# A change to a kernel

A Trainium2 kernel in Tile. Each change is traced through the code before it is run; then its result is given, and at the end why.

## The inputs

From the reference program:

~~~python
D_MODEL = 1024
BATCH = 1
SEQ = 2048
DEPTH = 1
CHUNK = 64
D_MIX = D_MODEL
HEAD_DIM = 64
ATT_WIDTH = 3 * D_MIX // 8
ATT_HEADS = ATT_WIDTH // HEAD_DIM
ATT_PAST_CHUNKS = 8
ATT_BAND = (ATT_PAST_CHUNKS + 1) * CHUNK
REL_CLIP = 128
ML_WIDTH = 3 * D_MIX // 8
ML_HEADS = ML_WIDTH // HEAD_DIM
CONV_WIDTH = 4
GLA_WIDTH = D_MIX - ATT_WIDTH - ML_WIDTH
GLA_HEADS = 4
GLA_DV = GLA_WIDTH // GLA_HEADS
GLA_DK = GLA_DV // 2
GLA_KW = GLA_HEADS * GLA_DK
GLA_RANK = 16
GLA_TAU = 16.0
IN_SPLITS = (ATT_WIDTH, ATT_WIDTH, ATT_WIDTH, ATT_WIDTH,
             ML_WIDTH, ML_WIDTH, ML_WIDTH, ML_WIDTH, ML_HEADS, ML_HEADS, ML_WIDTH,
             GLA_KW, GLA_KW, GLA_WIDTH, GLA_RANK, GLA_WIDTH)
D_IN = sum(IN_SPLITS)
EPS = 1e-6
NEG = -1e30
kernel_name = "hymba_chunk_attn_mlstm_gla_trunk"
_drawn_inputs = setup_inputs
def setup_inputs(seed: int = 0) -> dict:
    key = jax.random.key(seed)
    ks = jax.random.split(key, 12)
    f32 = jnp.float32
    x = jax.random.normal(ks[0], (BATCH, SEQ, D_MODEL), f32)
    norm_g = 1.0 + 0.1 * jax.random.normal(ks[1], (DEPTH, D_MODEL), f32)
    w_in = jax.random.normal(ks[2], (DEPTH, D_MODEL, D_IN), f32) * D_MODEL ** -0.5
    f_bias = jnp.broadcast_to(jnp.linspace(3.0, 6.0, ML_HEADS, dtype=f32), (DEPTH, ML_HEADS))
    i_bias = 0.1 * jax.random.normal(ks[3], (DEPTH, ML_HEADS), f32)
    b_gates = jnp.concatenate([i_bias, f_bias + 0.1 * jax.random.normal(ks[4], (DEPTH, ML_HEADS), f32)], axis=-1)
    conv_w = jax.random.normal(ks[5], (DEPTH, CONV_WIDTH, 2 * ML_WIDTH), f32) * CONV_WIDTH ** -0.5
    w_alpha = jax.random.normal(ks[6], (DEPTH, GLA_RANK, GLA_KW), f32) * GLA_RANK ** -0.5
    b_alpha = 0.1 * jax.random.normal(ks[7], (DEPTH, GLA_KW), f32)
    rel_bias = 0.1 * jax.random.normal(ks[8], (DEPTH, ATT_HEADS, 2 * REL_CLIP + 1), f32)
    ml_norm_g = 1.0 + 0.1 * jax.random.normal(ks[9], (DEPTH, ML_WIDTH), f32)
    gla_norm_g = 1.0 + 0.1 * jax.random.normal(ks[10], (DEPTH, GLA_WIDTH), f32)
    k_out, k_fin = jax.random.split(ks[11])
    w_out = jax.random.normal(k_out, (DEPTH, D_MIX, D_MODEL), f32) * D_MIX ** -0.5
    final_g = 1.0 + 0.1 * jax.random.normal(k_fin, (D_MODEL,), f32)
    return {"x": x, "norm_g": norm_g, "w_in": w_in, "b_gates": b_gates, "conv_w": conv_w,
            "w_alpha": w_alpha, "b_alpha": b_alpha, "rel_bias": rel_bias, "ml_norm_g": ml_norm_g,
            "gla_norm_g": gla_norm_g, "w_out": w_out, "final_g": final_g}
def setup_inputs(seed=0):
    import zlib
    import numpy as np
    out = dict(_drawn_inputs(seed))
    spreads = {}
    factors = {'b_alpha': 4.268, 'rel_bias': 22.3, 'ml_norm_g': 3.071}
    for name, (base, spread) in spreads.items():
        noise = np.random.default_rng([zlib.crc32(name.encode()), seed]).standard_normal(out[name].shape)
        drawn = base * np.exp(spread * noise) if base else spread * noise
        out[name] = __import__('jax').numpy.asarray(drawn.astype(out[name].dtype))
    for name, factor in factors.items():
        out[name] = (out[name] * factor).astype(out[name].dtype)
    return out
~~~

## The kernel

This version passes the check below. Parts that the changes do not touch are left out, as marked.

~~~python
from contextlib import ExitStack, nullcontext
import concourse.bass as bass
import concourse.tile as tile
from concourse import mybir
from concourse.masks import make_identity
from concourse._compat import with_exitstack
FP32 = mybir.dt.float32
FR = mybir.dt.float32r
AF = mybir.ActivationFunctionType
ALU = mybir.AluOpType
AX = mybir.AxisListType
PSUM = bass.MemoryType.PSUM
DRAM = bass.MemoryType.DRAM
P = 128
D = 1024
KT = D // P
QT = 512
ST = 256
L = 128
NC = QT // L
AH, MH, GH = 6, 6, 4
EPS = 1e-6
NEG = -1e30
AHEAD = 1500
G0 = 96
LO_POOL = (3, 7)
LO_ORDER = (0, 1, 2, 3, 5, 6, 4, 7)
class Flow:
    def __init__(self):
        self.t = 0.0
        self.chains = {}
        self.idle = []
    def start(self, name, gen):
        assert name not in self.chains, name
        self.chains[name] = [gen, self.t]
    def step(self, name):
        c = self.chains[name]
        try:
            pe, gap = next(c[0])
        except StopIteration:
            del self.chains[name]
            return
        self.t += pe
        c[1] = self.t + gap
    def piece(self, us):
        self.t += us
        for n in list(self.chains):
            if n in self.chains and self.chains[n][1] <= self.t:
                self.step(n)
    def need(self, name):
        while name in self.chains:
            n = min(self.chains, key=lambda m: self.chains[m][1])
            if self.chains[n][1] > self.t:
                self.idle.append((name, n, self.chains[n][1] - self.t))
                self.t = self.chains[n][1]
            self.step(n)
    finish = need
def run_all(gen):
    for _ in gen:
        pass
# ... lines 61 to 77 left out
def f32(ap):
    return ap.bitcast(FP32)
@with_exitstack
def trunk_kernel(ctx: ExitStack, tc: tile.TileContext, xT, x, w_f, w_t, w_o, w_gates, norm_g, conv_w,
                 gate_sel, one_row, bias, ml_g, gla_g, final_g, out):
    nc = tc.nc
    S = x.shape[0]
    NQ = S // QT
    dram = ctx.enter_context(tc.tile_pool(name="dram", bufs=1, space=DRAM))
    const = ctx.enter_context(tc.tile_pool(name="const", bufs=1))
    q_d = dram.tile([AH // 2, 2, P, S], FP32, name="q_d")
    k_d = dram.tile([AH, 2, 64, S], FP32, name="k_d")
    v_d = dram.tile([AH, P, S // P, P], FP32, name="v_d")
    nm_d = dram.tile([NQ, MH, QT], FP32, name="nm_d")
    il_d = dram.tile([NQ, MH, NC], FP32, name="il_d")
    ga_d = dram.tile([P, 3, S], FP32, name="ga_d")
    y_d = dram.tile([NQ, P, KT, QT], FP32, name="y_d")
    bt = const.tile([P, AH, 256], FP32, name="bt")
    early0 = ctx.enter_context(tc.tile_pool(name="early0", bufs=1))
    ident = const.tile([P, P], FP32, name="ident")
    make_identity(nc, ident)
    ones = const.tile([P, P], FP32, name="ones")
    nc.vector.memset(ones, 1.0)
    mhalf = const.tile([P, 16], FP32, name="mhalf")
    nc.vector.memset(mhalf, -0.5)
    turn = {"n": 0}
    def other():
        turn["n"] += 1
        return nc.gpsimd if turn["n"] % 3 == 0 else nc.vector
    ctx.enter_context(tc.manual_schedule(engines={mybir.EngineType.PE}))
    flow = Flow()
    psum_i = ctx.enter_context(tc.tile_pool(name="psum_i", bufs=2, space=PSUM))
    pg_ = ctx.enter_context(ExitStack())
    wring = pg_.enter_context(tc.tile_pool(name="wring", bufs=5))
    wraws = pg_.enter_context(tc.tile_pool(name="wraws", bufs=3))
    xs = pg_.enter_context(tc.tile_pool(name="xs", bufs=KT))
    ev = pg_.enter_context(tc.tile_pool(name="ev", bufs=2))
    with ExitStack() as pa_:
        psum = pa_.enter_context(tc.tile_pool(name="psum", bufs=1, space=PSUM))
        xraws = pa_.enter_context(tc.tile_pool(name="xraws", bufs=4, side="right"))
        gpool = pa_.enter_context(tc.tile_pool(name="gpool", bufs=5, side="right"))
        big = pa_.enter_context(tc.tile_pool(name="big", bufs=2, side="right"))
        one = pa_.enter_context(tc.tile_pool(name="one", bufs=1, side="right"))
        def bank(tag, n=1):
            return (psum_i if tag == "ip" else psum).tile([P, 512], FP32, name=tag, bufs=n)
        warm = bank("pw")
        for _ in range(14):
            nc.tensor.matmul(warm[:, 0:P], ones, ones, start=True, stop=True)
        def d_tile():
            return big.tile([P, 6, L], FP32, name="dd", bufs=2)
        ng = one.tile([P, KT], FP32, name="ng")
        cw = one.tile([P, 6, 4], FP32, name="cw")
        wg = one.tile([P, KT, 32], FP32, name="wg")
        nc.gpsimd.memset(wg, 0.0)
        onerow = one.tile([P, 1], FP32, name="onerow")
        gsel = one.tile([P, P + 64], FP32, name="gsel")
        zero6 = one.tile([P, 1], FP32, name="zero6")[G0:G0 + MH]
        nc.vector.memset(zero6, 0.0)
        mlg = one.tile([P, 3], FP32, name="mlg")
        rows = one.tile([P, QT], FP32, name="rows")
        nc.gpsimd.memset(rows, 0.0)
        Cbd = one.tile([P, 3, 130], FP32, name="Cbd")
        nc.gpsimd.memset(Cbd, 0.0)
        cap = one.tile([P, L], FP32, name="cap")
        nc.gpsimd.memset(cap, 0.0)
        nc.gpsimd.affine_select(out=cap, in_=cap, pattern=[[1, L]], compare_op=ALU.is_ge, fill=NEG, base=0, channel_multiplier=-1)
        rst16 = one.tile([P, ST], FP32, name="rst16")
        nc.vector.memset(rst16, 1.0)
        nc.vector.memset(rst16.rearrange("p (b i) -> p b i", i=16)[:, :, 0:1], 0.0)
        hsel = one.tile([P, 4], FP32, name="hsel")
        hs4 = one.tile([P, 4, 32], FP32, name="hs4")
        nc.vector.memset(hs4, 0.0)
        msk = one.tile([P, 8, 16], FP32, name="msk")
# ... lines 151 to 160 left out
        glg = one.tile([P, 2], FP32, name="glg")
        Kt = one.tile([P, 7, P], FP32, name="Kt")
        nc.gpsimd.memset(Kt, 0.0)
        Qb = one.tile([P, 8, 4, 16], FP32, name="Qb")
        nc.gpsimd.memset(Qb, 0.0)
        NP = 4
        prd = one.tile([P, NP, ST], FP32, name="prd")
        nc.gpsimd.memset(prd, 0.0)
        st = {"zb": None, "m": zero6, "S": None, "B": None}
        def g_tile(shape):
            return gpool.tile(shape, FP32, name="g")
        def load_consts():
            nc.sync.dma_start(cw, conv_w)
            nc.sync.dma_start(mlg, ml_g)
            nc.vector.tensor_scalar(mlg, mlg, 0.25, None, op0=ALU.mult)
            nc.sync.dma_start(glg, gla_g)
            nc.vector.tensor_scalar(glg, glg, 0.5, None, op0=ALU.mult)
        def w_tile(k):
            return wring.tile([P, 2 * D], FR, name="w").rearrange("p (k l n) -> p k l n", k=k, l=2)
        early_w = []
        def load_w(src, k):
            if early_w:
                return early_w.pop(0)
            w = w_tile(k)
            with tc.high_priority(offset=AHEAD):
                raw = wraws.tile([P, D], FP32, name="wraw")
                nc.sync.dma_start(raw, src)
                rv = raw.rearrange("p (k n) -> p k n", k=k)
                nc.scalar.copy(w[:, :, 0, :], rv)
                other().tensor_tensor(w[:, :, 1, :], rv, f32(w[:, :, 0, :]), op=ALU.subtract)
            return w
        def proj_g(name, X, out_, per, w=None):
            if w is None:
                w = load_w(w_f[_F.index(name)], KT)
            ps = bank("ip", 2)
            for k in range(KT):
                nc.tensor.matmul(ps, w[:, k, 0, :], X[k][:, 0, :], start=(k == 0), stop=False)
                nc.tensor.matmul(ps, w[:, k, 0, :], X[k][:, 1, :], start=False, stop=False)
                nc.tensor.matmul(ps, w[:, k, 1, :], X[k][:, 0, :], start=False, stop=(k == KT - 1))
                if k % per == per - 1:
                    yield
            out_.append(ps)
        def proj_f(name, X):
            out_ = []
            for _ in proj_g(name, X, out_, 4):
                flow.piece(12 * 0.227)
            return out_[0]
# ... lines 208 to 221 left out
        def log_sigmoid(pairs):
            for dst, src, ab in pairs:
                nc.scalar.activation(ab, src, AF.Abs)
                nc.vector.tensor_scalar(dst, src, 0.0, None, op0=ALU.min)
                nc.scalar.activation(ab, ab, AF.Exp, scale=-1.0)
            for dst, src, ab in pairs:
                nc.scalar.activation(ab, ab, AF.Ln, bias=1.0)
                nc.vector.tensor_tensor(dst, dst, ab, op=ALU.subtract)
        def prep_x(q):
            t0 = q * QT
            rs = big.tile([P, NC], FP32, name="rs")
            for tt in range(NC):
                xt = xraws.tile([P, D], FP32, name="xraw")
                tc.keep_in_program_order(nc.sync.dma_start(xt, x[t0 + tt * P:t0 + (tt + 1) * P, :]))
                nc.scalar.activation(xt, xt, AF.Square, accum_out=rs[:, tt:tt + 1])
            nc.vector.tensor_scalar(rs, rs, 1.0 / D, EPS, op0=ALU.mult, op1=ALU.add)
            nc.gpsimd.tensor_tensor(rs, rs, mhalf[:, 0:NC], op=ALU.pow)
            dg = g_tile([P, NC, P])
            for tt in range(NC):
                nc.vector.tensor_scalar(dg[:, tt, :], ident, rs[:, tt:tt + 1], None, op0=ALU.mult)
            return dg
        def prep(q, R, dg):
            t0 = q * QT
            while "gla_in" in flow.chains:
                yield 0.0, 1.0
            rb = bank("pw")
            nc.tensor.matmul(rb, ones, dg.rearrange("p a t -> p (a t)"), start=True, stop=True)
            rbs = g_tile([P, QT])
            nc.scalar.copy(rbs, rb)
            raws = []
            for g in range(4):
                raw = xraws.tile([P, 2, QT], FP32, name="xraw")
                nc.sync.dma_start(raw, xT[:, 2 * g:2 * g + 2, t0:t0 + QT])
                for j in range(2):
                    k = 2 * g + j
                    nc.vector.scalar_tensor_tensor(raw[:, j, :], raw[:, j, :], ng[:, k:k + 1], rbs, op0=ALU.mult, op1=ALU.mult)
                raws.append(raw)
            yield 0.9, 8.0
            gp = bank("pw")
            for g in range(4):
                for j in range(2):
                    k = 2 * g + j
                    nc.tensor.matmul(gp[32 * (k % 4):32 * (k % 4) + 32, :], wg[:, k, :], raws[g][:, j, :],
                                     start=(k < 4), stop=(k >= 4), skip_group_check=True)
                if g % 2 == 1:
                    yield 2.0, 2.0
            g1 = g_tile([P, QT])
            nc.scalar.activation(g1, gp, AF.Identity, bias=onerow)
            R["raws"], R["g1"] = raws, g1
        def prep_first():
            pin = tc.keep_in_program_order
            raws = []
            with tc.high_priority(offset=2 * AHEAD):
                pin(nc.sync.dma_start(ng, norm_g))
                for g in range(4):
                    raw = xraws.tile([P, 2, QT], FP32, name="xraw")
                    pin(nc.sync.dma_start(raw, xT[:, 2 * g:2 * g + 2, 0:QT]))
                    raws.append(raw)
                qk0 = big.tile([P, 6, QT], FP32, name="qk", bufs=1)
                gg0 = big.tile([P, 2, QT], FP32, name="gg", bufs=1)
                halves = [t.rearrange("p a t -> p (a t)") for t in (qk0[:, 0:2], qk0[:, 2:4], qk0[:, 4:6], gg0)]
                ws = []
                for n in ("gq", "gk"):
                    raw = wraws.tile([P, D], FP32, name="wraw")
# ... lines 286 to 294 left out
                def hi(w):
                    pin(nc.scalar.copy(w[0][:, :, 0, :], w[1]))
                def lo(eng, w):
                    return pin(eng.tensor_tensor(w[0][:, :, 1, :], w[1], f32(w[0][:, :, 0, :]), op=ALU.subtract))
                sqs = [big.tile([P, NC, 256], FP32, name="vg", bufs=1).rearrange("p c (a d) -> p (c a d)", a=2),
                       big.tile([P, 2, QT], FP32, name="zg", bufs=1).rearrange("p a t -> p (a t)")]
# ... lines 301 to 311 left out
                rs = big.tile([P, NC], FP32, name="rs")
# ... lines 313 to 325 left out
                X = [xs.tile([P, 2, QT], FR, name="x") for _ in range(KT)]
# ... lines 327 to 338 left out
            z = big.tile([P, 2, QT], FP32, name="zg", bufs=1)
# ... lines 340 to 362 left out
            with tc.high_priority(offset=AHEAD):
                hi(wt[3])
                last[1] = lo(nc.vector, wt[3]).ins
            load_consts()
            flow.t += 11.0
            early_w.extend(w for w, _ in wt)
            return g1, X, z
        def split_x(raws):
            X = []
            with tc.high_priority(offset=AHEAD):
                for g in range(4):
                    for j in range(2):
                        xk = xs.tile([P, 2, QT], FR, name="x")
                        nc.scalar.copy(xk[:, 0, :], raws[g][:, j, :])
                        other().tensor_tensor(xk[:, 1, :], raws[g][:, j, :], f32(xk[:, 0, :]), op=ALU.subtract)
                        X.append(xk)
            return X
        def gates(q, g1, R):
            t0 = q * QT
            pb = bank("pw")
            nc.tensor.matmul(pb[0:64], gsel[:, P:P + 64], g1, start=True, stop=True)
            gi = g_tile([P, QT])[G0:G0 + MH]
            fm = g_tile([P, QT])[G0:G0 + MH]
            nc.vector.tensor_copy(gi, pb[32:32 + MH])
            nc.scalar.copy(fm, pb[0:MH])
            yield 0.9, 3.0
            pa = bank("pw")
            nc.tensor.matmul(pa, gsel[:, 0:P], g1, start=True, stop=True)
            ls = big.tile([P, QT], FP32, name="ls", bufs=1)
            log_sigmoid([(ls, pa, g_tile([P, QT])), (fm, fm, g_tile([P, QT])[G0:G0 + MH])])
            R["ls"] = ls
            mr = g_tile([P, QT])[G0:G0 + MH]
            nc.vector.tensor_tensor_scan(mr, fm, gi, st["m"], op0=ALU.add, op1=ALU.max)
            bc = g_tile([P, QT])[G0:G0 + MH]
            for c in range(NC):
                cs = slice(c * L, (c + 1) * L)
                nc.vector.tensor_tensor_scan(bc[:, cs], ones[G0:G0 + MH], fm[:, cs], 0.0, op0=ALU.mult, op1=ALU.add)
            c4 = lambda t: t.rearrange("p (c t) -> p c t", t=L)
            nm = bc
            gb_ = gi
            nc.vector.tensor_tensor(gb_, gi, bc, op=ALU.subtract)
            nc.scalar.copy(rows[0:MH], gb_)
            nc.scalar.activation(rows[64:64 + MH], mr, AF.Exp, scale=-1.0)
            nc.vector.tensor_tensor(nm, bc, mr, op=ALU.subtract)
            nc.sync.dma_start(nm_d[q], nm)
            nc.vector.tensor_tensor(c4(gb_), c4(gb_), c4(nm)[:, :, L - 1:L].broadcast_to([MH, NC, L]), op=ALU.add)
            nc.scalar.activation(rows[32:32 + MH], gb_, AF.Exp)
            iw = rows[G0:G0 + MH]
            nc.vector.tensor_tensor(iw[:, 0:L], nm[:, 0:L], st["m"].broadcast_to([MH, L]), op=ALU.add)
            nc.vector.tensor_tensor(c4(iw)[:, 1:NC], c4(nm)[:, 1:NC], c4(mr)[:, 0:NC - 1, L - 1:L].broadcast_to([MH, NC - 1, L]),
                                    op=ALU.add)
            nc.scalar.activation(iw, iw, AF.Exp)
            ml = big.tile([P, 1], FP32, name="ml")[G0:G0 + MH]
            nc.vector.tensor_copy(ml, mr[:, QT - 1:QT])
            st["m"] = ml
            il = iw.rearrange("p (c t) -> p c t", t=L)[:, :, L - 1]
            nc.sync.dma_start(il_d[q], il)
            iwl = big.tile([P, MH, NC], FP32, name="iwl")
            nc.sync.dma_start(iwl, il_d[q].partition_broadcast(P))
            yield 0.9, 22.0
            rt_ps = bank("pw")
            for c in range(NC):
                nc.tensor.transpose(out=rt_ps[:, c * P:(c + 1) * P], in_=rows[:, c * L:(c + 1) * L], identity=ident)
            rt = big.tile([P, NC, 4, MH], FP32, name="rt")
            nc.vector.tensor_copy(rt, rt_ps.rearrange("p (c r e) -> p c r e", c=NC, r=4)[:, :, :, 0:MH])
            R["rt"] = rt
            R["iwl"] = iwl
            yield 0.5, 1.0
        def sig_tile(ps):
            th = ev.tile([P, QT], FP32, name="e")
            with tc.high_priority(offset=AHEAD):
                nc.scalar.activation(th, ps, AF.Tanh, scale=0.5)
            return th
        def silu_tile(ps):
            th = sig_tile(ps)
            with tc.high_priority(offset=AHEAD):
                nc.vector.scalar_tensor_tensor(th, th, 1.0, ps, op0=ALU.add, op1=ALU.mult)
            return th
        def proj_v(X):
            vg = big.tile([P, NC, 256], FP32, name="vg", bufs=1)
            vs = []
            def evac1(tt, ps):
                v = ev.tile([P, AH, 2, 64], FR, name="hl")
                v5 = v.rearrange("p (a b) l d -> p a b l d", b=2)
                pv4 = ps[:, 0:384].rearrange("p (a b d) -> p a b d", b=2, d=64)
                nc.scalar.copy(vg[:, tt, P:2 * P], ps[:, 384:512])
                for b in range(2):
                    nc.scalar.copy(v5[:, :, b, b, :], pv4[:, :, b, :])
                    nc.vector.tensor_tensor(v5[:, :, b, 1 - b, :], pv4[:, :, b, :], f32(v5[:, :, b, b, :]), op=ALU.subtract)
                t0 = st["q"] * QT + tt * P
                nc.sync.dma_start(v_d[:, :, t0 // P, :].rearrange("h t d -> t h d"), f32(v).rearrange("p h l d -> p h (l d)"))
            def evac0(tt, ps):
                v = big.tile([P, 6, 65], FP32, name="v", bufs=NC)
                vs.append(v)
                nc.scalar.activation(v[:, :, 0:64], ps[:, 0:384].rearrange("p (h d) -> p h d", h=6), AF.Copy, scale=1.0 / 32)
                nc.gpsimd.memset(v[:, :, 64:65], 1.0 / 32)
                nc.scalar.copy(vg[:, tt, 0:P], ps[:, 384:512])
# ... lines 460 to 463 left out
        def proj_z(X):
            z = big.tile([P, 2, QT], FP32, name="zg", bufs=1)
            pq = proj_f("gq", X)
            with tc.high_priority(offset=AHEAD):
                nc.scalar.activation(z[:, 0, :], pq, AF.Copy, scale=32.0 ** -0.5)
            pk = proj_f("gk", X)
            with tc.high_priority(offset=AHEAD):
                nc.scalar.copy(z[:, 1, :], pk)
            return z
        def proj_gg(X):
            gg = big.tile([P, 2, QT], FP32, name="gg", bufs=1)
            for b in range(2):
                ps = proj_f(f"gg{b}", X)
                th = silu_tile(ps)
                nc.gpsimd.tensor_scalar(gg[:, b, :], th, glg[:, b:b + 1], None, op0=ALU.mult)
            return gg
        def proj_m(X):
            qk = big.tile([P, 6, QT], FP32, name="qk", bufs=1)
            tail = big.tile([P, 6, 3], FP32, name="tail")
            for b in range(6):
                ps = proj_f(("mq" if b < 3 else "mk") + str(b % 3), X)
                zb = big.tile([P, 3 + QT], FP32, name="u", bufs=1)
                with tc.high_priority(offset=AHEAD):
                    nc.scalar.copy(zb[:, 3:], ps)
                if st["zb"] is None:
                    nc.gpsimd.memset(zb[:, 0:3], 0.0)
                else:
                    nc.gpsimd.tensor_copy(zb[:, 0:3], st["zb"][:, b, :])
                nc.gpsimd.tensor_copy(tail[:, b, :], zb[:, QT:QT + 3])
                acc = qk[:, b, :]
                nc.scalar.activation(acc, zb[:, 0:QT], AF.Copy, scale=cw[:, b, 0:1])
                for i in range(1, 4):
                    nc.vector.scalar_tensor_tensor(acc, zb[:, i:i + QT], cw[:, b, i:i + 1], acc, op0=ALU.mult, op1=ALU.add)
                th = ev.tile([P, QT], FP32, name="e")
                nc.scalar.activation(th, acc, AF.Tanh, scale=0.5)
                nc.vector.scalar_tensor_tensor(acc, th, 1.0, acc, op0=ALU.add, op1=ALU.mult)
            st["zb"] = tail
            return qk
        def proj_gm(X):
            gm = big.tile([P, 3, QT], FP32, name="gm", bufs=1)
            for a in range(3):
                th = sig_tile(proj_f(f"mo{a}", X))
                nc.gpsimd.tensor_scalar(th, th, 1.0, mlg[:, a:a + 1], op0=ALU.add, op1=ALU.mult)
                sl = silu_tile(proj_f(f"mg{a}", X))
                nc.gpsimd.tensor_tensor(gm[:, a, :], th, sl, op=ALU.mult)
            return gm
        def att_in(q, X, b, ps):
            t0 = q * QT
            if b >= 6:
                th = silu_tile(ps)
                nc.sync.dma_start(ga_d[:, b - 6, t0:t0 + QT], th)
                return
            hl = ev.tile([P, 2, QT], FR, name="hl")
            scl = 0.125 if b < 3 else 1.0
            with tc.high_priority(offset=AHEAD):
                nc.scalar.activation(hl[:, 0, :], ps, AF.Copy, scale=scl)
                nc.vector.scalar_tensor_tensor(hl[:, 1, :], ps, scl, f32(hl[:, 0, :]), op0=ALU.mult, op1=ALU.subtract)
            if b < 3:
                nc.sync.dma_start(q_d[b, :, :, t0:t0 + QT].rearrange("l d t -> d l t"), f32(hl))
            else:
                for h in range(2):
                    nc.sync.dma_start(k_d[2 * (b - 3) + h, :, :, t0:t0 + QT].rearrange("l d t -> d l t"),
                                      f32(hl[64 * h:64 * h + 64]))
        A_TILES = [f"a{c}{i}" for c in "qkg" for i in range(3)]
        kept = []
        def proj_a(q, X):
            for b, name in enumerate(A_TILES):
                if q == NQ - 1 and (kept or not flow.chains):
                    kept.append((b, name))
                    continue
                att_in(q, X, b, proj_f(name, X))
        def proj_kept(X):
            ws = []
            for i, (b, name) in enumerate(kept):
                while len(ws) < min(i + 5, len(kept)):
                    ws.append(load_w(w_f[_F.index(kept[len(ws)][1])], KT))
                out_ = []
                yield from proj_g(name, X, out_, 1, ws[i])
                att_in(NQ - 1, X, b, out_[0])
        def bias_rel():
            bc = big.tile([P, AH], FP32, name="sm")
            nc.sync.dma_start(bc, bias[:, :, 256])
            nc.scalar.activation(bc, bc, AF.Copy, scale=-1.0)
            nc.sync.dma_start(bt, bias[:, :, 0:256])
            for h in range(AH):
                nc.scalar.activation(bt[:, h, :], bt[:, h, :], AF.Identity, bias=bc[:, h:h + 1])
            nc.gpsimd.memset(bt[0:64, :, 192:256], NEG)
        def m_tile(shape):
            return big.tile(shape, FP32, name="m", bufs=3)
        def mlstm_out(q, hf, cs, R):
            while "gm" not in R:
                yield 0.0, 1.0
            gm = R["gm"]
            ht_ps = bank("mt")
            for p in range(3):
                nc.tensor.transpose(out=ht_ps[:, p * P:(p + 1) * P], in_=hf[:, p * P:(p + 1) * P], identity=ident)
            hbt = m_tile([P, 3, P])
            nc.vector.tensor_tensor(hbt, ht_ps[:, 0:384].rearrange("p (a t) -> p a t", a=3), gm[:, :, cs], op=ALU.mult)
            nc.sync.dma_start(y_d[q, :, 3:6, cs], hbt)
            yield 0.35, 1.0
        def held_out(q, held, R):
            for c in range(NC - 1):
                while len(held) <= c:
                    yield 0.0, 1.0
                while flow.t < held[c][2]:
                    yield 0.0, held[c][2] - flow.t
                yield from mlstm_out(q, *held[c][0:2], R)
        def mlstm(q, qk, vs, R, held=None):
            rt, iwl = R["rt"], R["iwl"]
            if held is not None:
                hbs = [xraws.tile([P, D], FP32, name="xraw") for _ in range(3)][0::2]
            def load_dd(c):
                dd = d_tile()
                nc.sync.dma_start(dd, nm_d[q, :, c * L:(c + 1) * L].partition_broadcast(P))
                return dd
            behind = None
            nxt = load_dd(0)
            for c in range(NC):
# ... lines 582 to 585 left out
                C = Cbd
# ... lines 587 to 646 left out
                sm = big.tile([P, 4, 2, 3], FP32, name="sm")
# ... lines 648 to 665 left out
        def n_tile(shape, name="n"):
            return big.tile(shape, FP32, name=name, bufs=1 if name == "dr" else 2)
        b16 = lambda t: t.rearrange("p (b i) -> p b i", i=16)
        def gla_in(q, z, R, G):
            NB = ST // 16
# ... lines 671 to 673 left out
            if q == NQ - 1:
                prd2 = xraws.tile([P, D], FP32, name="xraw").rearrange("p (e t) -> p e t", t=ST)
            ls_all = R["ls"]
            for sub in range(2):
                ts_ = slice(sub * ST, (sub + 1) * ST)
                qq, k, ls = z[:, 0, ts_], z[:, 1, ts_], ls_all[:, ts_]
                al = one.tile([P, ST], FP32, name="al")
                nc.scalar.activation(al, ls, AF.Exp, scale=1.0 / 16)
                gk = one.tile([P, ST], FP32, name="gk")
                nc.gpsimd.tensor_copy(gk, k)
                lc = big.tile([P, ST], FP32, name="lc")
                nc.vector.tensor_tensor_scan(lc, rst16, ls, 0.0, op0=ALU.mult, op1=ALU.add)
                qt = big.tile([P, ST], FP32, name="qt")
                nc.scalar.activation(qt, lc, AF.Exp, scale=1.0 / 16)
                dl = big.tile([P, 2, 8], FP32, name="dl")
# ... lines 689 to 693 left out
                Dt = big.tile([P, 2, 9, 9], FP32, name="Dt")
# ... lines 695 to 718 left out
        def gla_out(q, yc, gg, ts):
            y_ps = bank("gb" if q < NQ - 1 else "mt")
            for b in range(2):
                nc.tensor.transpose(out=y_ps[:, b * P:(b + 1) * P], in_=yc[:, b * P:(b + 1) * P], identity=ident)
            yt = n_tile([P, 2, P])
            nc.vector.tensor_tensor(yt, y_ps[:, 0:256].rearrange("p (b t) -> p b t", b=2), gg[:, :, ts], op=ALU.mult)
            nc.sync.dma_start(y_d[q, :, 6:8, ts], yt)
            yield 0.25, 0.5
        def held_gla(q, gg, held):
            for c in range(NC):
                while len(held) <= c:
                    yield 0.0, 1.0
                while flow.t < held[c][2]:
                    yield 0.0, held[c][2] - flow.t
                yield from gla_out(q, held[c][0], gg(), held[c][1])
        def gla(q, vg, gg, G, held=None):
            for sub in range(2):
# ... lines 736 to 739 left out
                lc, qt, Dt, dr = G[sub]
                ko = lc.rearrange("p (c b i) -> p c b i", c=2, i=16)
                q4 = qt.rearrange("p (c b i) -> p c b i", c=2, i=16)
                for c in range(2):
                    cs = slice(c * L, (c + 1) * L)
                    q0 = one.tile([P, 8, 16], FP32, name="q0")
                    nc.vector.tensor_tensor(q0, q4[:, c], Dt[:, c, 0:8, 0:1].broadcast_to([P, 8, 16]), op=ALU.mult)
                    kd = one.tile([P, 8, 16], FP32, name="kd")
                    nc.vector.tensor_tensor(kd, ko[:, c], Dt[:, c, 8, 1:9].unsqueeze(2).broadcast_to([P, 8, 16]), op=ALU.mult)
                    v = vg[:, 2 * sub + c, :]
                    for h in range(4):
                        r = slice(32 * h, 32 * h + 32)
                        nc.scalar.copy(Qb[r][:, :, h, :], b16(qt)[r, 8 * c:8 * c + 8, :])
                    for i in range(1, 8):
                        nc.gpsimd.tensor_tensor(Kt[:, i - 1, 0:16 * i].rearrange("p (b j) -> p b j", j=16), ko[:, c, 0:i, :],
# ... lines 755 to 757 left out
                    nc.tensor.transpose(out=tb[:, P:2 * P], in_=kd.rearrange("p b i -> p (b i)"), identity=ident)
                    of_ps = bank("ga")
                    for i in range(1, 8):
                        w = 64 if i < 5 else P
                        nc.tensor.matmul(of_ps[0:w, 64 * i:64 * i + 64], Kt[:, i - 1, 0:w], Qb[:, i, :, :].rearrange("p h i -> p (h i)"),
                                         start=True, stop=True)
                    kdt = big.tile([P, P], FP32, name="kdt", bufs=1)
                    nc.scalar.copy(kdt, tb[:, P:2 * P])
                    at = one.tile([P, 4, 8, 16], FP32, name="at")
                    dgv = tb[:, :P].rearrange("p (g e) -> p g e", g=4)
                    for h in range(4):
                        nc.vector.tensor_tensor(at[:, h].rearrange("p b (r g) -> p b r g", g=4),
                                                dgv[:, :, 4 * h:4 * h + 4].rearrange("p g r -> p r g").unsqueeze(1).broadcast_to([P, 8, 4, 4]),
                                                msk.rearrange("p b (r g) -> p b r g", g=4), op=ALU.mult)
                    ofv = of_ps.rearrange("p (b h i) -> p h b i", h=4, i=16)
                    for r, b in ((slice(0, 64), 1), (slice(64, P), 5)):
                        nc.vector.tensor_tensor(at[r, :, b:, :], ofv[r, :, b:, :], at[r, :, b:, :], op=ALU.add)
                    yield 1.2, 6.0 if held is None else 4.5
                    o_ps = bank("ga")
                    Sp = st["S"]
                    Sb = st["B"]
                    if Sb is not None:
                        nc.tensor.matmul(o_ps[:, 0:256], q0.rearrange("p b i -> p (b i)"), Sb.rearrange("p h d -> p (h d)"), start=True, stop=False)
# ... lines 781 to 783 left out
                    if t0 + cs.stop < S:
# ... lines 785 to 788 left out
                        Sn = big.tile([P, 64], FP32, name="Sst")
# ... lines 790 to 793 left out
                        Sbn = big.tile([P, 4, 64], FP32, name="Sbd")
# ... lines 795 to 799 left out
                    if held is not None:
                        if not held:
                            ocs = rows
                        elif len(held) == 2:
                            ocs = big.tile([P, 3 + QT], FP32, name="u", bufs=1)
# ... lines 805 to 809 left out
                    sm = big.tile([P, 4], FP32, name="sm4")
# ... lines 811 to 822 left out
        R = {}
        g1, X, z = prep_first()
        flow.start("gates", gates(0, g1, R))
        for q in range(NQ):
# ... lines 827 to 829 left out
            if q == NQ - 1:
# ... lines 831 to 839 left out
                M = dict(R)
# ... lines 841 to 845 left out
                flow.start("gla_out", held_gla(q, lambda: gg, gh))
                M["gm"] = proj_gm(X)
                proj_a(q, X)
                break
            z = proj_z(X) if q else z
            G = {}
            tail = proj_v(X)
            vs, vg = next(tail)
            gg = proj_gg(X)
            flow.start("gla_in", gla_in(q, z, R, G))
            next(tail)
            flow.start("gla", gla(q, vg, gg, G))
            flow.need("mlstm")
# ... lines 859 to 861 left out
            if q == 1:
                bias_rel()
            M = dict(R)
            flow.start("mlstm", mlstm(q, qk, vs, M))
            M["gm"] = proj_gm(X)
            R = {}
# ... lines 868 to 870 left out
            X = split_x(R["raws"])
            flow.start("gates", gates(q + 1, R["g1"], R))
        for name in ("gla", "gla_out", "mlstm", "mlstm_out"):
            flow.need(name)
    with ExitStack() as pb_:
        psum = pb_.enter_context(tc.tile_pool(name="psumb", bufs=2, space=PSUM, reuse_waits="tile"))
        early = pb_.enter_context(tc.tile_pool(name="early", bufs=1, side="right", reuse_waits="tile"))
        big = pb_.enter_context(tc.tile_pool(name="bbig", bufs=2, side="right", reuse_waits="tile"))
        one = early
        NB = {"s": 2, "tp": 3, "w": 1, "ip": 2}
        def pbank(tag):
            return (psum_i if tag == "ip" else psum).tile([P, 512], FP32, name=tag, bufs=NB[tag])
        mz = one.tile([P, 384], mybir.dt.bfloat16, name="mz", bufs=1)
        nc.gpsimd.memset(mz, 0.0)
        nc.gpsimd.memset(mz[64:128, 0:64], NEG)
        latep = ctx.enter_context(tc.tile_pool(name="late", bufs=1, reuse_waits="tile"))
        early2 = ctx.enter_context(tc.tile_pool(name="early2", bufs=1, reuse_waits="tile"))
        wo = {}
        fgs = []
        ys = [big.tile([P, 2, QT], FR, name="y", bufs=6) for _ in range(6)]
        ys.append(latep.tile([P, 2, QT], FR, name="y"))
        def load_wo(Y):
            lag = []
            turns = [0]
            def stage():
                turns[0] += 1
                if turns[0] % 2:
                    return latep.tile([P, D], FP32, name="xr", bufs=2)
                return wraws.tile([P, D], FP32, name="wraw")
            def put(w, raw, eng):
                lag.append((w, raw, eng))
                if len(lag) > 3:
                    split_late(*lag.pop(0))
            for n, k in enumerate((3, 4, 5, 6, 7, 0, 1, 2)):
                raw = stage()
                nc.sync.dma_start(raw, w_o[k])
                if n < 5:
                    w = wring.tile([P, 2 * D], FR, name="w").rearrange("p (l n) -> p l n", l=2)
                    wo[k, 0], wo[k, 1] = w[:, :, 0:512], w[:, :, 512:1024]
                    put(w, raw, other())
                else:
                    for j in range(2):
                        w = wo[k, j] = xs.tile([P, 2, 512], FR, name="x")
# ... lines 914 to 925 left out
        def load_final():
            for j in range(2):
                fg = ev.tile([P, QT], FP32, name="e")
                with tc.issue_after(loads[-1]):
                    nc.sync.dma_start(fg, final_g[512 * j:512 * j + 512].partition_broadcast(P))
                fgs.append(fg)
        def split_late(w, raw, eng):
            tc.keep_in_program_order(nc.scalar.copy(w[:, 0, :], raw))
            tc.keep_in_program_order(eng.tensor_tensor(w[:, 1, :], raw, f32(w[:, 0, :]), op=ALU.subtract))
        cur = {}
        loads = []
        def scores(q, h, out_):
# ... lines 938 to 941 left out
            qq = pool.tile([P, 2, QT], FR, name="qq")
# ... lines 943 to 946 left out
            kk = pool.tile([P, 1024], FR, name="kk")
            loads.append(dma.dma_start(f32(kk[:, :nk]), k_d[h, :, :, kb:kb + nk].rearrange("l d t -> (l d) t")).ins)
            vv = big.tile([P, 8, P], FR, name="vv", bufs=4)
# ... lines 950 to 953 left out
            for tt in range(NC):
# ... lines 955 to 967 left out
                if q == 0:
                    if tt < 2:
                        pair.append(big.tile([P, 640], FP32, name="pt", bufs=8))
                    pt = pair[(0, 1, 1, 0)[tt]]
                    pt = pt[:, (512, 384, 0, 0)[tt]:][:, 0:n]
                else:
                    pt = big.tile([P, 640], FP32, name="pt", bufs=8)
                sm = big.tile([P, 4], FP32, name="sm", bufs=8)
# ... lines 976 to 988 left out
        def y_tile(q, k):
            if len(ys) == 7 and (k == 7 or k < 3 and q == 1):
                ys.extend(ev.tile([P, 2, QT], FR, name="hl") for _ in range(2))
            if len(ys) == 9 and k < 3 and q == 1:
                ys.extend(xs.tile([P, 2, QT], FR, name="x") for _ in range(2))
            if k >= 3:
                return ys[(0, 1, 2, 6, 7)[k - 3]]
            return ys[3 + k if q % 2 == 0 else 8 + k]
        def split_y(src, q, k, eng):
            yk = y_tile(q, k)
            nc.scalar.copy(yk[:, 0, :], src)
            eng.tensor_tensor(yk[:, 1, :], src, f32(yk[:, 0, :]), op=ALU.subtract)
            return yk
        def mix(q, h, Y, vv, pts, nkb):
            mr = slice(64 * (h % 2), 64 * (h % 2) + 64)
            cr = slice(64 - 64 * (h % 2), 128 - 64 * (h % 2))
            if h % 2 == 0:
                cur["cc"] = big.tile([P, QT], FP32, name="cc")
                cur["gt"] = big.tile([P, QT], FP32, name="gt")
# ... lines 1008 to 1013 left out
            def turn_(pk):
# ... lines 1015 to 1023 left out
                ph = big.tile([P, 512], FR, name="ph", bufs=3)
                pl = big.tile([P, 512], FR, name="pl", bufs=3)
# ... lines 1026 to 1029 left out
            def to(b, r=slice(0, P)):
                return op[r, use[b][0] * P:use[b][0] * P + P * len(use[b])]
            def pv(pk):
                for b in pk:
                    nc.tensor.matmul(to(b), vv[:, b, :], src[b][0], start=not done, stop=False, skip_group_check=True)
                    done.append(b)
                for b in pk:
                    nc.tensor.matmul(to(b, slice(0, 64)), vv[:, b, 64 * (h % 2):64 * (h % 2) + 64], src[b][1],
                                     start=False, stop=(len(done) == nkb and b == pk[-1]), skip_group_check=True)
# ... lines 1039 to 1055 left out
        def two(a, b):
            yield from a
            yield from b
        def attention0(Y, nxt):
            done = []
            for h in range(AH):
                b = mix(0, h - 2, Y, *done[h - 2]) if h >= 2 else None
                yield from merge(scores(0, h, done), b, 6, 6)
            yield from merge(scores(1, 0, nxt), two(mix(0, AH - 2, Y, *done[AH - 2]), mix(0, AH - 1, Y, *done[AH - 1])), 8, 12)
        def attention(q, Y, done):
            for h in range(len(done), AH + 1):
                a = scores(q, h, done) if h < AH else None
                b = mix(q, h - 1, Y, *done[h - 1]) if h else None
                yield from merge(a, b, 8, 10, -12)
        def out_mm(q, Y):
            for tt in range(NC):
# ... lines 1072 to 1074 left out
                xr = latep.tile([P, D], FP32, name="xr", bufs=2)
                nc.sync.dma_start(xr, x[ts_, :])
                sm = big.tile([P, 4], FP32, name="sm4")
# ... lines 1078 to 1087 left out
                for j in range(2):
# ... lines 1089 to 1099 left out
                    jk = latep.tile([P, 512], FP32, name="jk")
# ... lines 1101 to 1122 left out
        def load_y(q, Y, k):
            raw = wraws.tile([P, D], FP32, name="wraw")[:, 0:QT]
            with tc.issue_after(loads[-3]):
                nc.sync.dma_start(raw, y_d[q, :, k, :])
            Y[k] = split_y(raw, q, k, nc.vector if k % 2 else nc.gpsimd)
        YN = 4 * 2 * KT
        YA = {}
# ... lines 1130 to 1137 left out
        parts, left = out_mm(0, YA), 10
# ... lines 1139 to 1146 left out
        for q in range(1, NQ):
            YB = {}
# ... lines 1149 to 1153 left out
            YA = YB
# ... lines 1155 to 1157 left out
_SPLIT = [384] * 8 + [6, 6, 384, 128, 128, 256, 16, 256]
_NAMES = ["aq", "ak", "av", "ag", "mq", "mk", "mv", "mo", "mi", "mf", "mg", "gq", "gk", "gv", "ga", "gg"]
_F = ([f"mq{i}" for i in range(3)] + [f"mk{i}" for i in range(3)] + ["gq", "gk"] + [f"aq{i}" for i in range(3)]
      + [f"ak{i}" for i in range(3)] + [f"ag{i}" for i in range(3)] + [f"mo{i}" for i in range(3)]
      + [f"mg{i}" for i in range(3)] + [f"gg{i}" for i in range(2)])
def _layout(inputs):
# ... lines 1164 to 1166 left out
    S = x.shape[0]
# ... lines 1168 to 1172 left out
    def blk_f(m):
        return m.reshape(KT, P, P).transpose(1, 0, 2).reshape(P, KT * P)
    def blk_t(m):
        return m.reshape(4, 2, P, 512).transpose(0, 2, 1, 3).reshape(4, P, 2 * 512)
    cat = lambda *n: np.concatenate([col[i] for i in n], 1)
    def etile(n):
        if n in ("gq", "gk"):
            return col[n]
        i = int(n[2])
        return col[n[:2]][:, i * P:(i + 1) * P]
    wo = a["w_out"][0]
    o = {}
    o["xT"] = np.ascontiguousarray(x.T.reshape(KT, P, S).transpose(1, 0, 2))
    o["x"] = x
    o["w_f"] = np.ascontiguousarray(np.stack([blk_f(etile(n)) for n in _F]))
    o["w_t"] = np.ascontiguousarray(np.stack([blk_t(np.concatenate([col["mv"], col["gv"][:, 0:P]], 1)),
                                              blk_t(np.concatenate([col["av"], col["gv"][:, P:2 * P]], 1))]))
    o["w_o"] = np.ascontiguousarray(wo.reshape(KT, P, D))
    o["w_gates"] = np.ascontiguousarray(cat("ga", "mi", "mf").reshape(KT, P, 28).transpose(1, 0, 2))
    o["norm_g"] = np.ascontiguousarray(a["norm_g"][0].reshape(KT, P).T)
    o["conv_w"] = np.ascontiguousarray(a["conv_w"][0].reshape(4, 6, P).transpose(2, 1, 0))
    gs = np.zeros((4, 32, P + 64), np.float32)
    gs[:, 0:16, 0:P] = a["w_alpha"][0]
    for h in range(MH):
        gs[:, 22 + h, P + 3 * (h % 2) + h // 2] = 1.0
        gs[:, 16 + h, P + 32 + 3 * (h % 2) + h // 2] = 1.0
    gs[0, 28, 0:P] = a["b_alpha"][0]
    gs[0, 28, P:P + MH] = a["b_gates"][0][MH:][[0, 2, 4, 1, 3, 5]]
    gs[0, 28, P + 32:P + 32 + MH] = a["b_gates"][0][:MH][[0, 2, 4, 1, 3, 5]]
    gs = gs.reshape(P, P + 64)
    o["one_row"] = np.zeros((P, 1), np.float32)
    o["one_row"][28] = 1.0
    o["gate_sel"] = gs
    rel = np.clip(np.arange(P)[:, None] + 128 - np.arange(256)[None, :], -128, 128) + 128
    rel = np.concatenate([rel, np.full((P, 1), 256)], 1)
    o["bias"] = np.ascontiguousarray(a["rel_bias"][0][:, rel].transpose(1, 0, 2))
    o["ml_g"] = np.ascontiguousarray(a["ml_norm_g"][0].reshape(3, P).T)
    o["gla_g"] = np.ascontiguousarray(a["gla_norm_g"][0].reshape(2, P).T)
    o["final_g"] = np.ascontiguousarray(a["final_g"])
    return o
def _build(nc, arrays, S):
    h = {n: nc.dram_tensor(f"in_{n}", v.shape, mybir.dt.from_np(v.dtype), kind="ExternalInput").ap() for n, v in arrays.items()}
    out = nc.dram_tensor("out_0", (S, D), FP32, kind="ExternalOutput").ap()
    with tile.TileContext(nc, schedule_with_timeline_sim=True) as tc:
        trunk_kernel(tc, h["xT"], h["x"], h["w_f"], h["w_t"], h["w_o"], h["w_gates"], h["norm_g"], h["conv_w"],
                     h["gate_sel"], h["one_row"], h["bias"], h["ml_g"], h["gla_g"], h["final_g"], out)
def kernel(**inputs):
    import concourse.bacc as _bacc
    from concourse.bass_utils import run_bass_kernel_spmd as _run
    arrays = _layout(inputs)
    S = arrays["x"].shape[0]
    nc = _bacc.Bacc("TRN2", target_bir_lowering=False, num_devices=1, dynamic_dma_scratch_size=512)
    _build(nc, arrays, S)
    r = _run(nc, [{f"in_{n}": v for n, v in arrays.items()}], core_ids=[0])
    return r.results[0]["out_0"].reshape(1, S, D)
~~~

## The check

Each version is built for the chip and then run in the instruction-level simulator with its race detector on. The run must end, and the outputs must be finite and agree with the reference within bounds. A version can fail by a data race, a semaphore race, a deadlock, NaN or inf, wrong values, a read of memory that it has not written, or a refusal by the build. The simulator fills memory that was never written with NaN and refuses most reads of bytes that still belong to an earlier tile. Tile gives a tile its slot at its first write; tiles of one tag take their slots in the order in which the code first writes them, while other ready work may be reordered; a deadlock over slots is found when the kernel is built.

## Change 1, to the kernel above

~~~diff
--- before.py
+++ after.py
@@ -130,7 +130,7 @@
         wg = one.tile([P, KT, 32], FP32, name="wg")
         nc.gpsimd.memset(wg, 0.0)
         onerow = one.tile([P, 1], FP32, name="onerow")
-        gsel = one.tile([P, P + 64], FP32, name="gsel")
+        gsel = one.tile([P, P + 48], FP32, name="gsel")
         zero6 = one.tile([P, 1], FP32, name="zero6")[G0:G0 + MH]
         nc.vector.memset(zero6, 0.0)
         mlg = one.tile([P, 3], FP32, name="mlg")
@@ -159,8 +159,11 @@
             for r in range(4):
                 nc.vector.memset(hs4[32 * h:32 * h + 32, r, 4 * h + r:4 * h + r + 1], 1.0)
         glg = one.tile([P, 2], FP32, name="glg")
-        Kt = one.tile([P, 7, P], FP32, name="Kt")
-        nc.gpsimd.memset(Kt, 0.0)
+        Kh = one.tile([P, 4, 64], FP32, name="Kh")
+        nc.gpsimd.memset(Kh, 0.0)
+        Kl = one.tile([P, 3, P], FP32, name="Kt")
+        nc.gpsimd.memset(Kl, 0.0)
+        Kt = [Kh[:, i] for i in range(4)] + [Kl[:, i] for i in range(3)]
         Qb = one.tile([P, 8, 4, 16], FP32, name="Qb")
         nc.gpsimd.memset(Qb, 0.0)
         NP = 4
@@ -168,7 +171,8 @@
         nc.gpsimd.memset(prd, 0.0)
         st = {"zb": None, "m": zero6, "S": None, "B": None}
         def g_tile(shape):
-            return gpool.tile(shape, FP32, name="g")
+            t = gpool.tile([P, 3 + QT], FP32, name="g")[:, 0:QT]
+            return t.rearrange("p (c t) -> p c t", c=shape[1]) if len(shape) > 2 else t
         def load_consts():
             nc.sync.dma_start(cw, conv_w)
             nc.sync.dma_start(mlg, ml_g)
@@ -380,7 +384,7 @@
         def gates(q, g1, R):
             t0 = q * QT
             pb = bank("pw")
-            nc.tensor.matmul(pb[0:64], gsel[:, P:P + 64], g1, start=True, stop=True)
+            nc.tensor.matmul(pb[0:48], gsel[:, P:P + 48], g1, start=True, stop=True)
             gi = g_tile([P, QT])[G0:G0 + MH]
             fm = g_tile([P, QT])[G0:G0 + MH]
             nc.vector.tensor_copy(gi, pb[32:32 + MH])
@@ -431,7 +435,7 @@
         def sig_tile(ps):
             th = ev.tile([P, QT], FP32, name="e")
             with tc.high_priority(offset=AHEAD):
-                nc.scalar.activation(th, ps, AF.Tanh, scale=0.5)
+                st["th"] = nc.scalar.activation(th, ps, AF.Tanh, scale=0.5).ins
             return th
         def silu_tile(ps):
             th = sig_tile(ps)
@@ -482,7 +486,7 @@
             tail = big.tile([P, 6, 3], FP32, name="tail")
             for b in range(6):
                 ps = proj_f(("mq" if b < 3 else "mk") + str(b % 3), X)
-                zb = big.tile([P, 3 + QT], FP32, name="u", bufs=1)
+                zb = gpool.tile([P, 3 + QT], FP32, name="g") if b % 2 else big.tile([P, 3 + QT], FP32, name="u", bufs=1)
                 with tc.high_priority(offset=AHEAD):
                     nc.scalar.copy(zb[:, 3:], ps)
                 if st["zb"] is None:
@@ -499,13 +503,17 @@
                 nc.vector.scalar_tensor_tensor(acc, th, 1.0, acc, op0=ALU.add, op1=ALU.mult)
             st["zb"] = tail
             return qk
-        def proj_gm(X):
+        def proj_gm(X, shift=None):
             gm = big.tile([P, 3, QT], FP32, name="gm", bufs=1)
             for a in range(3):
                 th = sig_tile(proj_f(f"mo{a}", X))
+                if shift:
+                    next(shift)
                 nc.gpsimd.tensor_scalar(th, th, 1.0, mlg[:, a:a + 1], op0=ALU.add, op1=ALU.mult)
                 sl = silu_tile(proj_f(f"mg{a}", X))
                 nc.gpsimd.tensor_tensor(gm[:, a, :], th, sl, op=ALU.mult)
+                if shift:
+                    next(shift)
             return gm
         def att_in(q, X, b, ps):
             t0 = q * QT
@@ -546,8 +554,11 @@
             nc.scalar.activation(bc, bc, AF.Copy, scale=-1.0)
             nc.sync.dma_start(bt, bias[:, :, 0:256])
             for h in range(AH):
-                nc.scalar.activation(bt[:, h, :], bt[:, h, :], AF.Identity, bias=bc[:, h:h + 1])
+                yield
+                with tc.issue_after(st["th"]):
+                    nc.scalar.activation(bt[:, h, :], bt[:, h, :], AF.Identity, bias=bc[:, h:h + 1])
             nc.gpsimd.memset(bt[0:64, :, 192:256], NEG)
+            yield
         def m_tile(shape):
             return big.tile(shape, FP32, name="m", bufs=3)
         def mlstm_out(q, hf, cs, R):
@@ -751,7 +762,7 @@
                         r = slice(32 * h, 32 * h + 32)
                         nc.scalar.copy(Qb[r][:, :, h, :], b16(qt)[r, 8 * c:8 * c + 8, :])
                     for i in range(1, 8):
-                        nc.gpsimd.tensor_tensor(Kt[:, i - 1, 0:16 * i].rearrange("p (b j) -> p b j", j=16), ko[:, c, 0:i, :],
+                        nc.gpsimd.tensor_tensor(Kt[i - 1][:, 0:16 * i].rearrange("p (b j) -> p b j", j=16), ko[:, c, 0:i, :],
                                                 Dt[:, c, i, 1:1 + i].unsqueeze(2).broadcast_to([P, i, 16]), op=ALU.mult)
                     tb = bank("gb")
                     nc.tensor.transpose(out=tb[:, 0:P], in_=dr[:, cs], identity=ident)
@@ -759,7 +770,7 @@
                     of_ps = bank("ga")
                     for i in range(1, 8):
                         w = 64 if i < 5 else P
-                        nc.tensor.matmul(of_ps[0:w, 64 * i:64 * i + 64], Kt[:, i - 1, 0:w], Qb[:, i, :, :].rearrange("p h i -> p (h i)"),
+                        nc.tensor.matmul(of_ps[0:w, 64 * i:64 * i + 64], Kt[i - 1], Qb[:, i, :, :].rearrange("p h i -> p (h i)"),
                                          start=True, stop=True)
                     kdt = big.tile([P, P], FP32, name="kdt", bufs=1)
                     nc.scalar.copy(kdt, tb[:, P:2 * P])
@@ -859,11 +870,12 @@
             qk = proj_m(X)
             dg = prep_x(q + 1)
             flow.need("gates")
-            if q == 1:
-                bias_rel()
+            shift = bias_rel() if q == 1 else None
+            if shift:
+                next(shift)
             M = dict(R)
             flow.start("mlstm", mlstm(q, qk, vs, M))
-            M["gm"] = proj_gm(X)
+            M["gm"] = proj_gm(X, shift)
             R = {}
             flow.start("prep", prep(q + 1, R, dg))
             proj_a(q, X)
@@ -1191,7 +1203,7 @@
     o["w_gates"] = np.ascontiguousarray(cat("ga", "mi", "mf").reshape(KT, P, 28).transpose(1, 0, 2))
     o["norm_g"] = np.ascontiguousarray(a["norm_g"][0].reshape(KT, P).T)
     o["conv_w"] = np.ascontiguousarray(a["conv_w"][0].reshape(4, 6, P).transpose(2, 1, 0))
-    gs = np.zeros((4, 32, P + 64), np.float32)
+    gs = np.zeros((4, 32, P + 48), np.float32)
     gs[:, 0:16, 0:P] = a["w_alpha"][0]
     for h in range(MH):
         gs[:, 22 + h, P + 3 * (h % 2) + h // 2] = 1.0
@@ -1199,7 +1211,7 @@
     gs[0, 28, 0:P] = a["b_alpha"][0]
     gs[0, 28, P:P + MH] = a["b_gates"][0][MH:][[0, 2, 4, 1, 3, 5]]
     gs[0, 28, P + 32:P + 32 + MH] = a["b_gates"][0][:MH][[0, 2, 4, 1, 3, 5]]
-    gs = gs.reshape(P, P + 64)
+    gs = gs.reshape(P, P + 48)
     o["one_row"] = np.zeros((P, 1), np.float32)
     o["one_row"][28] = 1.0
     o["gate_sel"] = gs
~~~

### Trace

**Step 1, the diff in order.**
- `gsel` goes from `P + 64` to `P + 48` columns, tag "gsel" in `one`.
- `Kt` becomes a list over `Kh` [P,4,64] and `Kl` [P,3,P] (tag "Kt"), both memset.
- `g_tile` always takes a [P,515] tile of tag "g" (5 slots) and returns a 512-column view, reshaped for 3-D shapes.
- The `gates` matmul writes `pb[0:48]` of a "pw" bank.
- `sig_tile` keeps its Tanh instruction in `st["th"]`.
- `proj_m` takes `zb` from tag "g" on odd `b` and from "u" on even `b`.
- `proj_gm` gains `shift`, advanced twice per `a`.
- `bias_rel` becomes a generator whose six bias activations sit under `issue_after`.
- Two `gla` lines index the list.
- The q loop creates and starts the generator.
- `_layout` sizes `gs` to 48 extra columns.

**Step 2, gsel.** The host writes columns `P + 3*(h%2) + h//2`, at most P+5, and `P + 32 + 3*(h%2) + h//2`, at most P+37, for `h` 0..5. The one row 28 writes `P:P+6` and `P+32:P+38`. All are below P+48. The reshape of (4,32,176) to (128,176) matches `gsel`. The load itself is in a left-out line; it fits if it names whole tensors, as the declared shapes agree. The matmul `gsel[:, P:P + 48]` gives 48 output partitions starting at 0. The readers take `pb[32:32 + MH]`, rows 32 to 37, and `pb[0:MH]`; both are written. One matmul with start and stop accumulates nothing, so the Trainium skill's rule that PSUM bits go by whole quadrant has no stale sum to expose here.

**Step 3, Kt.** First trip i=1: `Kt[0]` is `Kh[:, 0]`, and 16 columns are written out of 64. Trip i=4: `Kh[:, 3]`, columns 0:64, exactly full. Trip i=5: `Kl[:, 0]`, columns 0:80 of 128. Trip i=7: `Kl[:, 2]`, columns 0:112. In the matmul, `w` is 64 for i<5 and P otherwise, which equals each view's width, so the output `of_ps[0:w, ...]` matches the stationary columns. Are the unwritten columns clean? Each memset covers its whole tile, and every chunk rewrites the same prefix, so the suffix stays zero. `ofv[64:128]` is read from b=5 on only, which the i≥5 matmuls write. The values equal the earlier ones.

**Step 4, g_tile views.** `g_tile([P, NC, P])` yields 512 columns split as c=4, t=128. `dg[:, tt, :]` and `dg.rearrange("p a t -> p (a t)")` are contiguous merges. The [P,QT] users get a 512-wide view and slice `[G0:G0 + MH]` from it. Could a caller ask for another width and now get 512? Every printed caller asks for QT or for [P,NC,P]. `prep_first`, the remainder of `gla` and others are partly left out, so no guess is made there. Space: "g" grows 12 bytes before padding on five slots, while `Kt` drops from 3584 to 2560 bytes and `gsel` by 64, so the right side shrinks on balance.

**Step 5, slots of tag "g" with zb among them.** Can a sixth live tile arise? A `zb` is written and read wholly between two `proj_f` calls, with no `flow.piece` inside, so it is never live while a chain steps. Its readers (tail copy, `acc` activation, three STTs) need no other "g" tile. What is live when it arrives? Before gates' first step: `g1`. After it: `g1`, `gi`, `fm`, so `zb` is the fourth. Gates' second step is one piece of code: `pa` consumes `g1`, then two `ab` tiles are written beside `gi` and `fm`, then `mr` and `bc`. With `dg` from `prep_x`, which comes after `proj_m`, the count is `dg`, `gi`, `fm` and two temporaries, five, and `mr` follows the temporaries' last reads. After step 2 none of gates' "g" tiles is read later.

Since first writes within a tag follow code order, a later `zb` cannot overtake gates' tiles. The `acc` write needs the single `qk` slot; `flow.need("mlstm")` is called before `proj_m`, so the older readers are already in the code. PE projections wait for "ip" banks that `zb` copies free, and those copies wait only on earlier code. No cycle follows from the printed lines.

**Step 6, bytes of zb.** Columns 3:515 come from `nc.scalar.copy(zb[:, 3:], ps)`, and columns 0:3 from the memset or from `st["zb"]`. Taps i=1..3 read up to column 514, which is written. The tail reads `QT:QT+3`, 512 to 514, also written. Tile tracks these accesses for either pool. The held "u" tile of the last `gla` still names a live tag of the same shape, so that request stays valid.

**Step 7, the generator count.** At q=1 the first `next(shift)` loads `bc` and `bt`, negates `bc` and stops at the yield of h=0. `proj_gm` advances six times: a=0 does h=0 and h=1, a=1 does h=2 and h=3, a=2 does h=4 and then h=5. The sixth advance also runs the memset and stops at the added last `yield`, so StopIteration is not raised. All six heads are biased, and the NEG memset follows them in code order on overlapping bytes, so it lands after. For q=0 and q=2 `shift` is None; the last quarter calls `proj_gm(X)` with the default.

**Step 8, issue_after.** `st["th"]` is set long before, in q=0's `proj_gg`, and again by `sig_tile` just before each advance. The `.ins` form matches `loads.append(...).ins`. Both instructions are on ScalarE, so the edge is a queue order from an earlier instruction to a later one, and it cannot point backwards. The data needs of `bt` and `bc` remain tracked by Tile. The `with` block closes before the next yield, so it does not leak onto the projections' instructions.

**Step 9, tag "sm" of big.** `bc` now stays live through `proj_gm`, and the mlstm chain, started after the first advance, takes `sm = big.tile([P, 4, 2, 3], name="sm")` for each chunk. The tag has two slots. `bc` holds one, so while it is live a chunk's `sm` uses the other. Does chunk c's `sm` survive past chunk c+1's first write? The body (lines 648 to 665) is left out. The printed deferred work, `mlstm_out`, takes `hf`, `cs` and `R`, not `sm`, so nothing printed carries it over. A cycle would need such a carry-over before the sixth advance releases `bc`. The printed lines give no failure, only a residual risk.

**Step 10, bt.** Are its bytes read before the shift ends? The attention phase begins after the q loop, and its uses are left out. In program order q=1's `proj_gm` completes well before it, so the shifted table is the one later code sees.

**Step 11, weighing.** No fault was found. The riskiest new access is `bc` in the two-slot "sm" ring across the mlstm chain; `mlstm_out`'s arguments, which leave out `sm`, support the reading that one slot is enough. Next is `zb` in the "g" ring, closed by the absence of any yield between its first write and last read. The forecast is that the version should pass, with a slot deadlock as the likeliest alternative.

Verdict before the run: it passes the check (chance of passing: 84 in 100).

### Result

The version passed the check. It also gave the right result on a Trainium2 chip.

## Why change 1 passed

A near version was refused by the build:

~~~text
ValueError: Not enough space for pool "one" with 22.5 kb per partition, max_allocated=0 in MemoryType.SB. There was 22.4375 kb per partition left
  Pool allocated at kernel.py:120
  line 1226, in kernel: _build(nc, arrays, S)
  line 1218, in _build: trunk_kernel(tc, h["xT"], h["x"], h["w_f"], h["w_t"], h["w_o"], h["w_gates"], h["norm_g"], h["conv_w"],
~~~

From that version to this one (the hunks that bear on the fault; 4 others are left out):

~~~diff
--- before.py
+++ after.py
@@ -160,6 +160,9 @@
                 nc.vector.memset(hs4[32 * h:32 * h + 32, r, 4 * h + r:4 * h + r + 1], 1.0)
         glg = one.tile([P, 2], FP32, name="glg")
-        Kt = one.tile([P, 7, P], FP32, name="Kt")
-        nc.gpsimd.memset(Kt, 0.0)
+        Kh = one.tile([P, 4, 64], FP32, name="Kh")
+        nc.gpsimd.memset(Kh, 0.0)
+        Kl = one.tile([P, 3, P], FP32, name="Kt")
+        nc.gpsimd.memset(Kl, 0.0)
+        Kt = [Kh[:, i] for i in range(4)] + [Kl[:, i] for i in range(3)]
         Qb = one.tile([P, 8, 4, 16], FP32, name="Qb")
         nc.gpsimd.memset(Qb, 0.0)
@@ -753,5 +763,5 @@
                         nc.scalar.copy(Qb[r][:, :, h, :], b16(qt)[r, 8 * c:8 * c + 8, :])
                     for i in range(1, 8):
-                        nc.gpsimd.tensor_tensor(Kt[:, i - 1, 0:16 * i].rearrange("p (b j) -> p b j", j=16), ko[:, c, 0:i, :],
+                        nc.gpsimd.tensor_tensor(Kt[i - 1][:, 0:16 * i].rearrange("p (b j) -> p b j", j=16), ko[:, c, 0:i, :],
                                                 Dt[:, c, i, 1:1 + i].unsqueeze(2).broadcast_to([P, i, 16]), op=ALU.mult)
                     tb = bank("gb")
@@ -761,5 +771,5 @@
                     for i in range(1, 8):
                         w = 64 if i < 5 else P
-                        nc.tensor.matmul(of_ps[0:w, 64 * i:64 * i + 64], Kt[:, i - 1, 0:w], Qb[:, i, :, :].rearrange("p h i -> p (h i)"),
+                        nc.tensor.matmul(of_ps[0:w, 64 * i:64 * i + 64], Kt[i - 1], Qb[:, i, :, :].rearrange("p h i -> p (h i)"),
                                          start=True, stop=True)
                     kdt = big.tile([P, P], FP32, name="kdt", bufs=1)
~~~

SBUF space was the place where this change could most easily have broken. `g_tile` now takes `[P, 3 + QT]`: 515 × 4 = 2060 bytes instead of 2048. If slots round to 32 bytes, that is 32 more on each of five, 160 in all. Cutting `gsel` to `P + 48` returns only 64.

The near version had both edits but still held `Kt = one.tile([P, 7, P], ...)`, 3584 bytes. The build refused it: pool "one" needed 22.5 kb and 22.4375 kb were left, a shortfall of 64 bytes. The split into `Kh` (4 × 64 × 4 = 1024) and `Kl` (3 × 128 × 4 = 1536) takes 2560 bytes, so "one" falls by 1024 to 21.5 kb, 960 bytes inside the room. The four other differing hunks are not printed; the diff's heading sets them apart from those that bear on the fault.

The smaller tiles stay correct because i = 1..4 write at most `16 * 4` = 64 columns, which is `Kh`'s width, and `w = 64 if i < 5 else P` matches each view passed as `Kt[i - 1]`. The memsets of `Kh` and `Kl` zero the tails. The deciding rule, that a pool must fit the bytes left, comes from the message.

The trace in hindsight. Step 4 decided the space question: "`Kt` drops from 3584 to 2560 bytes and `gsel` by 64" recounts to 1088 bytes saved, against 60 raw or, with 32-byte rounding, 160 spent. It formed no total, so it did not show how near the limit lay, and step 11 ranked the "sm" ring as the riskiest access instead. Step 3 closes the narrowed operands correctly. Steps 2, 4, 9 and 10 rested partly on left-out lines and said so. The pass settles the slot-deadlock doubts of steps 5 and 9 for the build, and the chip result covers the values of that run.

To carry over. When a change widens a multi-slot SBUF tile and narrows others to pay for it, sum bytes times slots with padding on both sides, then check that every write and operand width still fits the narrowed tile.
